# A change to a kernel

A Trainium2 kernel in Tile. Each change is traced through the code before it is run; then its result is given, and at the end why.

## The reference

~~~python
import jax, jax.numpy as jnp
from jax import lax
import numpy as np
D_MODEL = 1024
BATCH = 1
SEQ = 512
DEPTH = 2
CHUNK = 64
Q_BLOCK = 128
N_A_LAYERS = DEPTH // 2
N_B_LAYERS = DEPTH - N_A_LAYERS
CONV_WIDTH = 31
D_FF = 4 * D_MODEL
N_HEADS = 8
QK_NOPE_DIM = 128
QK_ROPE_DIM = 64
QK_HEAD_DIM = QK_NOPE_DIM + QK_ROPE_DIM
V_HEAD_DIM = 128
Q_LORA_RANK = 384
KV_LORA_RANK = 256
ROPE_BASE = 10000.0
RMS_EPS = 1e-6
LN_EPS = 1e-5
kernel_name = "yoco_conformer_conv_mla_hybrid"
def rms_norm(x, g):
    xf = x.astype(jnp.float32)
    y = xf * lax.rsqrt(jnp.mean(xf * xf, axis=-1, keepdims=True) + RMS_EPS)
    return (y * g.astype(jnp.float32)).astype(x.dtype)
def layer_norm(x, g, b):
    xf = x.astype(jnp.float32)
    mu = jnp.mean(xf, axis=-1, keepdims=True)
    xc = xf - mu
    var = jnp.mean(xc * xc, axis=-1, keepdims=True)
    y = xc * lax.rsqrt(var + LN_EPS) * g.astype(jnp.float32) + b.astype(jnp.float32)
    return y.astype(x.dtype)
def rope_tables(seq):
    inv = 1.0 / (ROPE_BASE ** (jnp.arange(0, QK_ROPE_DIM, 2, dtype=jnp.float32) / QK_ROPE_DIM))
    pos = jnp.arange(seq, dtype=jnp.float32)
    ang = pos[:, None] * inv[None, :]
    return jnp.cos(ang), jnp.sin(ang)
def apply_rope(x, cos, sin):
    xf = x.astype(jnp.float32)
    half = QK_ROPE_DIM // 2
    x1, x2 = xf[..., :half], xf[..., half:]
    out = jnp.concatenate([x1 * cos - x2 * sin, x1 * sin + x2 * cos], axis=-1)
    return out.astype(x.dtype)
def conformer_conv(h, w_pw1, b_pw1, w_dw, b_dw, ln_g, ln_b, w_pw2, b_pw2):
    u = h @ w_pw1 + b_pw1
    a, gate = jnp.split(u, 2, axis=-1)
    u = a * jax.nn.sigmoid(gate)
    u = jnp.pad(u, ((0, 0), (CONV_WIDTH - 1, 0), (0, 0)))
    u = lax.conv_general_dilated(u, w_dw[:, None, :], window_strides=(1,), padding='VALID',
                                 dimension_numbers=('NWC', 'WIO', 'NWC'),
                                 feature_group_count=D_MODEL) + b_dw
    u = jax.nn.silu(layer_norm(u, ln_g, ln_b))
    return u @ w_pw2 + b_pw2
def squared_relu_mlp(h, w1, w2):
    return jnp.square(jax.nn.relu(h @ w1)) @ w2
def mla_shared_kv(h, kv_in_g, w_dkv, kv_norm_g, w_kr, w_uk, w_uv, cos, sin):
    b, s, _ = h.shape
    hn = rms_norm(h, kv_in_g)
    c_kv = rms_norm(hn @ w_dkv, kv_norm_g)
    k_rope = apply_rope(hn @ w_kr, cos, sin)
    k_nope = (c_kv @ w_uk).reshape(b, s, N_HEADS, QK_NOPE_DIM)
    v = (c_kv @ w_uv).reshape(b, s, N_HEADS, V_HEAD_DIM)
    return k_nope, k_rope, v
def mla_attention(hn, w_dq, q_norm_g, w_uq, w_o, k_nope, k_rope, v, cos, sin):
    b, s, _ = hn.shape
    q = (rms_norm(hn @ w_dq, q_norm_g) @ w_uq).reshape(b, s, N_HEADS, QK_HEAD_DIM)
    q_nope = q[..., :QK_NOPE_DIM]
    q_rope = apply_rope(q[..., QK_NOPE_DIM:], cos[:, None, :], sin[:, None, :])
    scale = QK_HEAD_DIM ** -0.5
    key_chunk = jnp.arange(s) // CHUNK
    def block(i):
        start = i * Q_BLOCK
        qn = lax.dynamic_slice_in_dim(q_nope, start, Q_BLOCK, axis=1)
        qr = lax.dynamic_slice_in_dim(q_rope, start, Q_BLOCK, axis=1)
        sc = (jnp.einsum('bqhd,bkhd->bhqk', qn, k_nope, preferred_element_type=jnp.float32)
              + jnp.einsum('bqhr,bkr->bhqk', qr, k_rope, preferred_element_type=jnp.float32)) * scale
        q_chunk = (start + jnp.arange(Q_BLOCK)) // CHUNK
        mask = key_chunk[None, :] <= q_chunk[:, None]
        sc = jnp.where(mask[None, None], sc, -jnp.inf)
        p = jax.nn.softmax(sc, axis=-1).astype(v.dtype)
        return jnp.einsum('bhqk,bkhd->bqhd', p, v)
    o = lax.map(block, jnp.arange(s // Q_BLOCK))
    o = jnp.transpose(o, (1, 0, 2, 3, 4)).reshape(b, s, N_HEADS * V_HEAD_DIM)
    return o @ w_o
def setup_inputs(seed: int = 0) -> dict:
    key = jax.random.key(seed)
    ks = jax.random.split(key, 40)
    f32 = jnp.float32
    def nrm(k, shape, fan_in):
        return jax.random.normal(k, shape, f32) * (fan_in ** -0.5)
    def gain(k, shape):
        return 1.0 + 0.1 * jax.random.normal(k, shape, f32)
    def bias(k, shape):
        return 0.02 * jax.random.normal(k, shape, f32)
    D = D_MODEL
    return {
        "x": jax.random.normal(ks[0], (BATCH, SEQ, D), f32),
        "mix_pre_g": gain(ks[1], (DEPTH, D)),
        "mix_post_g": gain(ks[2], (DEPTH, D)),
        "ffn_pre_g": gain(ks[3], (DEPTH, D)),
        "ffn_post_g": gain(ks[4], (DEPTH, D)),
        "w_ff1": nrm(ks[5], (DEPTH, D, D_FF), D),
        "w_ff2": nrm(ks[6], (DEPTH, D_FF, D), D_FF),
        "conv_w_pw1": nrm(ks[7], (N_A_LAYERS, D, 2 * D), D),
        "conv_b_pw1": bias(ks[8], (N_A_LAYERS, 2 * D)),
        "conv_w_dw": nrm(ks[9], (N_A_LAYERS, CONV_WIDTH, D), CONV_WIDTH),
        "conv_b_dw": bias(ks[10], (N_A_LAYERS, D)),
        "conv_ln_g": gain(ks[11], (N_A_LAYERS, D)),
        "conv_ln_b": bias(ks[12], (N_A_LAYERS, D)),
        "conv_w_pw2": nrm(ks[13], (N_A_LAYERS, D, D), D),
        "conv_b_pw2": bias(ks[14], (N_A_LAYERS, D)),
        "mla_w_dq": nrm(ks[15], (N_B_LAYERS, D, Q_LORA_RANK), D),
        "mla_q_norm_g": gain(ks[16], (N_B_LAYERS, Q_LORA_RANK)),
        "mla_w_uq": nrm(ks[17], (N_B_LAYERS, Q_LORA_RANK, N_HEADS * QK_HEAD_DIM), Q_LORA_RANK),
        "mla_w_o": nrm(ks[18], (N_B_LAYERS, N_HEADS * V_HEAD_DIM, D), N_HEADS * V_HEAD_DIM),
        "kv_in_g": gain(ks[19], (D,)),
        "kv_w_dkv": nrm(ks[20], (D, KV_LORA_RANK), D),
        "kv_norm_g": gain(ks[21], (KV_LORA_RANK,)),
        "kv_w_kr": nrm(ks[22], (D, QK_ROPE_DIM), D),
        "kv_w_uk": nrm(ks[23], (KV_LORA_RANK, N_HEADS * QK_NOPE_DIM), KV_LORA_RANK),
        "kv_w_uv": nrm(ks[24], (KV_LORA_RANK, N_HEADS * V_HEAD_DIM), KV_LORA_RANK),
    }
def reference(x, mix_pre_g, mix_post_g, ffn_pre_g, ffn_post_g, w_ff1, w_ff2,
              conv_w_pw1, conv_b_pw1, conv_w_dw, conv_b_dw, conv_ln_g, conv_ln_b,
              conv_w_pw2, conv_b_pw2, mla_w_dq, mla_q_norm_g, mla_w_uq, mla_w_o,
              kv_in_g, kv_w_dkv, kv_norm_g, kv_w_kr, kv_w_uk, kv_w_uv):
    cos, sin = rope_tables(x.shape[1])
    h = x
    k_nope = k_rope = v = None
    for layer in range(DEPTH):
        if layer == N_A_LAYERS:
            k_nope, k_rope, v = mla_shared_kv(h, kv_in_g, kv_w_dkv, kv_norm_g, kv_w_kr,
                                              kv_w_uk, kv_w_uv, cos, sin)
        hn = rms_norm(h, mix_pre_g[layer])
        if layer < N_A_LAYERS:
            a = layer
            m = conformer_conv(hn, conv_w_pw1[a], conv_b_pw1[a], conv_w_dw[a], conv_b_dw[a],
                               conv_ln_g[a], conv_ln_b[a], conv_w_pw2[a], conv_b_pw2[a])
        else:
            bl = layer - N_A_LAYERS
            m = mla_attention(hn, mla_w_dq[bl], mla_q_norm_g[bl], mla_w_uq[bl], mla_w_o[bl],
                              k_nope, k_rope, v, cos, sin)
        h = h + rms_norm(m, mix_post_g[layer])
        f = squared_relu_mlp(rms_norm(h, ffn_pre_g[layer]), w_ff1[layer], w_ff2[layer])
        h = h + rms_norm(f, ffn_post_g[layer])
    return h
_drawn_inputs = setup_inputs
def setup_inputs(seed=0):
    import zlib
    import numpy as np
    out = dict(_drawn_inputs(seed))
    spreads = {}
    factors = {'conv_b_pw1': 2.948, 'conv_ln_b': 2.856, 'mla_q_norm_g': 3.893}
    for name, (base, spread) in spreads.items():
        noise = np.random.default_rng([zlib.crc32(name.encode()), seed]).standard_normal(out[name].shape)
        drawn = base * np.exp(spread * noise) if base else spread * noise
        out[name] = __import__('jax').numpy.asarray(drawn.astype(out[name].dtype))
    for name, factor in factors.items():
        out[name] = (out[name] * factor).astype(out[name].dtype)
    return out
~~~

## The kernel

This version passes the check below. Parts that the changes do not touch are left out, as marked.

~~~python
from contextlib import ExitStack
import concourse.bass as bass
import concourse.tile as tile
from concourse import mybir
from concourse.masks import make_identity
from concourse._compat import with_exitstack
F32 = mybir.dt.float32
F32R = mybir.dt.float32r
AF = mybir.ActivationFunctionType
ALU = mybir.AluOpType
PSUM = bass.MemoryType.PSUM
P = 128
T = 512
D = 1024
KT = D // P
TAPS = 31
PAD = TAPS - 1
NH = 8
RMS_EPS = 1e-6
LN_EPS = 1e-5
NEG = -1.0e30
FULL = (0, T)
HA = (0, T // 2)
HB = (T // 2, T // 2)
VEC = {}
# ... lines 26 to 36 left out
NVEC = _n
PROJECTIONS = {
# ... lines 39 to 50 left out
BLK = {}
_cols, _names = [], []
GAINS = {"dq": "mix_pre1", "dkv": "kvin_g", "kr": "kvin_g"}
def _blk(name, cols=1024):
    BLK[name] = len(_cols)
    _names.append(name)
    _cols.append(cols)
for _c in range(8):
    _blk(("pw1", _c))
# ... lines 60 to 62 left out
def _ff(layer):
    for q in range(4):
        for m in range(8):
            _blk(("ff1", layer, q, m))
        for m in range(8):
            _blk(("ff2", layer, q, m))
# ... lines 69 to 76 left out
        _blk(_key, {"uv": 512, "uqr": 384, "uq": 384, "uk": 256}[_key[0]])
for _m in range(8):
    _blk(("wo", _m))
_ff(1)
NBLK = len(_cols)
CONV = "VGVVTTTT"
R = 4
NJ = 9
GROUPS = P // 32
LN_ORDER = (0, 2, 1, 4, 3, 5, 6, 7)
T_BLOCKS = [c for c in range(KT) if CONV[c] == "T"]
CW_COLS = GROUPS * NJ * R
class View:
    def __init__(self, tile, path=()):
        self.tile, self.path = tile, path
    def _then(self, name, *a, **k):
        return View(self.tile, self.path + ((name, a, k),))
    def __getitem__(self, key):
        return self._then("__getitem__", key)
    def bitcast(self, dt):
        return self._then("bitcast", dt)
    def rearrange(self, pattern, **k):
        return self._then("rearrange", pattern, **k)
    def to_broadcast(self, shape):
        return self._then("to_broadcast", shape)
    def on(self, ap):
        for name, a, k in self.path:
            ap = getattr(ap, name)(*a, **k)
        return ap
class Tag:
    def __init__(self, pool, name, count, shape, fifo):
        self.pool, self.name, self.count, self.shape, self.fifo = pool, name, count, shape, fifo
        self.tiles = []
        self.model = self.make(f"{name}_", F32, 0)
    def make(self, name, dtype, place):
        return self.pool.tile(self.shape, dtype, tag=f"{self.name}{place}", name=name, bufs=1)
class Tile:
    def __init__(self, tag, dtype):
        self.tag, self.n, self.dtype = tag, len(tag.tiles), dtype
        self.users, self.live = [], []
        self.real = None
class Op:
    def __init__(self, n):
        self.n, self.ways = n, []
        self.succs, self.npreds, self.tiles = [], 0, []
    def choose(self, way):
        self.engine, self.method, self.args, self.kwargs, self.cost = way
class Engine:
    def __init__(self, program, name):
        self.program, self.name = program, name
    def __getattr__(self, method):
        return lambda *a, **k: self.program.record((self.name, method, a, k))
ENGINES = ("tensor", "vector", "scalar", "gpsimd", "sync")
SAME = {"tensor": 0.0, "vector": 130.0, "scalar": 130.0, "gpsimd": 100.0, "sync": 0.0}
OTHER = 190.0
FLEX = ("pw2", "uq", "uk", "uv", "uqr", "wo")
WSTEP = 512
TAPS_AFTER = {5: (4,), 7: (5, 6)}
VG = ("vector", "gpsimd")
HOLD, SLACK = -1.0, 1000.0
def _size(ap):
    n = 1
    for _, c in list(ap.ap)[1:]:
        n *= c
    return n
def _box(ap, whole):
    if whole:
        return (0, 1 << 30, 0, 1 << 30)
    dims = list(ap.ap)
    p0, c0 = divmod(ap.offset, dims[0][0])
    return (p0, p0 + dims[0][1], c0, c0 + 1 + sum((n - 1) * s for s, n in dims[1:]))
def _meet(a, b):
    return a[0] < b[1] and b[0] < a[1] and a[2] < b[3] and b[2] < a[3]
class Program:
    def __init__(self, nc):
        self.nc, self.ops = nc, []
        for e in ENGINES:
            setattr(self, e, Engine(self, e))
    def tile(self, tag, dtype=F32):
        t = Tile(tag, dtype)
        tag.tiles.append(t)
        return View(t)
    def model(self, view):
        t = view.tile
        return view.on(t.tag.model if t.dtype == F32 else t.tag.model.bitcast(t.dtype))
    def record(self, *ways):
        op = Op(len(self.ops))
        self.ops.append(op)
        for engine, method, args, kwargs in ways:
            outs, ins = [], []
            for i, a in enumerate(args):
                if isinstance(a, View):
                    (outs if i == 0 else ins).append(a)
            for k, a in kwargs.items():
                if isinstance(a, View):
                    (outs if k in ("out", "accum_out") else ins).append(a)
            aps = [self.model(v) for v in outs], [self.model(v) for v in ins]
            if not op.ways:
                for write, views in ((False, ins), (True, outs)):
                    for view, ap in zip(views, aps[0 if write else 1]):
                        self.touch(op, view.tile, write, _box(ap, ap.tensor.space != bass.MemoryType.SB))
            op.ways.append((engine, method, args, kwargs, self.cost(engine, method, kwargs, *aps)))
        op.choose(op.ways[0])
    def copy(self, out, in_, engines=("scalar", "vector")):
        ways = {
            "scalar": ("scalar", "activation", (out, in_, AF.Copy), {}),
            "vector": ("vector", "tensor_copy", (), {"out": out, "in_": in_}),
            "gpsimd": ("gpsimd", "tensor_copy", (), {"out": out, "in_": in_}),
        }
        self.record(*[ways[e] for e in engines])
    def square(self, out, in_, engines=("scalar", "vector")):
        ways = {"scalar": ("scalar", "activation", (out, in_, AF.Square), {})}
        for e in ("vector", "gpsimd"):
            ways[e] = (e, "tensor_tensor", (), {"out": out, "in0": in_, "in1": in_, "op": ALU.mult})
        self.record(*[ways[e] for e in engines])
    def binary(self, engines, **k):
        self.record(*[(e, "tensor_tensor", (), k) for e in engines])
    def touch(self, op, t, write, box):
        if not t.users or t.users[-1] is not op:
            t.users.append(op)
            op.tiles.append(t)
        keep = []
        for o, w, b in t.live:
            if (w or write) and o is not op and _meet(b, box):
                self.edge(o, op)
                inside = box[0] <= b[0] and b[1] <= box[1] and box[2] <= b[2] and b[3] <= box[3]
                if write and inside:
                    continue
            keep.append((o, w, b))
        keep.append((op, write, box))
        t.live = keep
    def edge(self, a, b):
        if a.succs and a.succs[-1] is b:
            return
        a.succs.append(b)
        b.npreds += 1
    def cost(self, engine, method, kwargs, outs, ins):
        n = max([_size(a) for a in outs + ins] or [1])
        if engine == "tensor":
            n = _size(outs[0])
            if ins[0].dtype == F32R:
                return 2.0 + max(107.0, n / 2.4)
            return 2.0 + max(214.0, n / 0.6)
        few = sum(_size(a) == 1 for a in ins) if n > 8 else 0
        psum = any(a.tensor.space == PSUM for a in outs + ins)
        if engine == "vector":
            wide = [a for a in ins if _size(a) > 1]
            rate = 1.042 if len(wide) > 1 or psum else 0.521
            return 68 + rate * n + 62 * few
        if engine == "scalar":
            if method == "dma_start":
                return 60.0
            few += "accum_out" in kwargs
            return (51 if psum else 94) + 0.833 * n + 93 * few
        if engine == "gpsimd":
            if method == "dma_start":
                return 1040.0
            return 150 + 2.1 * n if len(ins) > 1 else 36 + 0.84 * n
        return 450.0
    def arrival(self, op, end, state):
        if "dma" not in op.method:
            return end
        n = max(_size(self.model(v)) for v in list(op.args) + list(op.kwargs.values()) if isinstance(v, View))
        state[0] = max(state[0], end + 650) + n * 1.42
        return state[0] + 850
    def due(self, start):
        for op in reversed(self.ops):
            late = start[op.n] if op.engine == "tensor" else 1e12
            for s in op.succs + op.slot_succs:
                lat = SAME[op.engine] if s.engine == op.engine else OTHER
                late = min(late, s.due - lat - op.cost - (2000 if op.engine == "sync" else 0))
            op.due = late
            op.rank = op.n if op.engine == "tensor" else late
    def slots(self, tags):
        for op in self.ops:
            op.slot_succs = []
        for tag in tags:
            if not tag.fifo:
                continue
            order = sorted((t for t in tag.tiles if t.users), key=lambda t: t.users[0].n)
            for a, b in zip(order, order[tag.count:]):
                for u in a.users[-2:]:
                    u.slot_succs.append(b.users[0])
    def schedule(self, tags):
        from heapq import heappush, heappop
        for op in self.ops:
            op.left, op.at, op.done, op.held = op.npreds, 0.0, False, 0.0
        for tag in tags:
            tag.order = sorted((t for t in tag.tiles if t.users), key=lambda t: t.users[0].n)
            for i, t in enumerate(tag.order):
                t.rank, t.place, t.remaining, t.end = i, None, len(t.users), 0.0
            tag.free = [(0.0, p) for p in range(tag.count)]
            tag.low, tag.waiting = 0, []
        clock = dict.fromkeys(ENGINES, 0.0)
        future = {e: [] for e in ENGINES}
        avail = {e: [] for e in ENGINES}
        plan = {e: sorted((op for op in self.ops if op.ways[0][0] == e), key=lambda op: op.rank) for e in ENGINES}
        head = dict.fromkeys(ENGINES, 0)
        dma = [0.0]
        start = [0.0] * len(self.ops)
        sequence = []
        def earlier(tag, t):
            while tag.low < len(tag.order) and tag.order[tag.low].place is not None:
                tag.low += 1
            return sum(tag.order[i].place is None for i in range(tag.low, t.rank))
        def later(op, at):
            for way in op.ways:
                heappush(future[way[0]], (at, op.n, op))
        def wake(tag, now):
            for op in tag.waiting:
                later(op, now)
            tag.waiting = []
        def blocked(op, now):
            for t in op.tiles:
                if t.place is not None:
                    continue
                if len(t.tag.free) <= earlier(t.tag, t):
                    t.tag.waiting.append(op)
                    return True
                soon = min(t.tag.free)[0]
                if soon > now:
                    later(op, soon)
                    return True
            return False
        def better(op, e, cost, now):
            for f, _, _, _, c in op.ways:
                if f != e:
                    queue = sum(o.cost for _, _, o in avail[f] if not o.done and o is not op and o.rank < op.rank)
                    done = max(clock[f], now) + queue + c
                    if done < now + cost or (c > cost and done + SLACK < op.rank):
                        return True
            return False
        def urgent(op, e, cost, now):
            if op.held > HOLD:
                return False
            return any(
                at < now + cost - 100 and not o.done and o.rank + SLACK < op.rank for at, _, o in future[e]
            )
        for op in self.ops:
            if not op.left:
                later(op, 0.0)
        while len(sequence) < len(self.ops):
            best = None
            for e in ENGINES:
                if avail[e]:
                    t = clock[e]
                elif future[e]:
                    t = max(clock[e], future[e][0][0])
                else:
                    continue
                if best is None or t < best[0]:
                    best = (t, e)
            if best is None:
                raise RuntimeError("no order")
            now, e = best
            clock[e] = now
            while future[e] and future[e][0][0] <= now:
                _, _, op = heappop(future[e])
                if not op.done:
                    heappush(avail[e], (op.rank, op.n, op))
            op = None
            while avail[e]:
                _, _, o = heappop(avail[e])
                if o.done or blocked(o, now):
                    continue
                way = next(w for w in o.ways if w[0] == e)
                if len(o.ways) > 1 and better(o, e, way[4], now):
                    heappush(future[e], (now + 150, o.n, o))
                    continue
                if e != "tensor" and urgent(o, e, way[4], now):
                    o.held += 150
                    heappush(future[e], (now + 150, o.n, o))
                    continue
                op = o
                break
            if op is None:
                continue
            op.choose(way)
            op.done = True
            for t in op.tiles:
                if t.place is None:
                    t.place = min(t.tag.free)[1]
                    t.tag.free.remove(min(t.tag.free))
                    wake(t.tag, now)
            start[op.n] = now
            sequence.append((op, way))
            end = now + op.cost
            clock[e] = end
            there = self.arrival(op, end, dma)
            for t in op.tiles:
                t.end = max(t.end, there + OTHER)
                t.remaining -= 1
                if not t.remaining:
                    t.tag.free.append((t.end, t.place))
                    wake(t.tag, now)
            for s in op.succs:
                same = len(s.ways) == 1 and s.engine == e
                s.at = max(s.at, there + (SAME[e] if same else OTHER))
                s.left -= 1
                if not s.left:
                    later(s, s.at)
        return max(clock.values()), start, sequence
    def run(self, tags, rounds=8):
        self.slots(tags)
        pace, start = 0.0, [0.0] * len(self.ops)
        for op in self.ops:
            start[op.n] = pace
            if op.engine == "tensor":
                pace += op.cost
        best = None
        for _ in range(rounds):
            self.due(start)
            span, start, sequence = self.schedule(tags)
            if best is None or span < best[0]:
                self.start = start
                best = span, sequence, {t: t.place for tag in tags for t in tag.tiles}
        span, sequence, places = best
        self.span = span
        def real(a):
            if not isinstance(a, View):
                return a
            t = a.tile
            if t.real is None:
                t.real = t.tag.make(f"{t.tag.name}{t.n}", t.dtype, places[t])
            return a.on(t.real)
        for op, way in sequence:
            op.choose(way)
            self.issue(op, [real(a) for a in op.args], {k: real(a) for k, a in op.kwargs.items()})
    def issue(self, op, args, kwargs):
        return getattr(getattr(self.nc, op.engine), op.method)(*args, **kwargs)
@with_exitstack
def trunk(ctx: ExitStack, tc: tile.TileContext, xT, wts, vec, rope, cw, out):
    pool = ctx.enter_context(tc.tile_pool(name="sb", bufs=1))
    psum = ctx.enter_context(tc.tile_pool(name="ps", bufs=1, space=PSUM))
    dram = ctx.enter_context(tc.tile_pool(name="dram", bufs=1, space=bass.MemoryType.DRAM))
    nc = Program(tc.nc)
    tags = []
    def tag(name, n, shape, where=pool, fifo=False):
        tags.append(Tag(where, name, n, shape, fifo))
        return tags[-1]
    def one(name, shape):
        return nc.tile(tag(name, 1, shape))
    RAW = tag("raw", 3, [P, D], fifo=True)
    WH = tag("wh", 6, [P, D], fifo=True)
    WL = tag("wl", 6, [P, D], fifo=True)
    BIG = tag("big", 49, [P, T])
    TMP = tag("tmp", 8, [P, T])
    PR = tag("pr", 2, [P, T])
    MM = tag("mm", 6, [P, T], psum, fifo=True)
    BC = tag("bc", 2, [P, T], psum, fifo=True)
    STAT = tag("stat", 8, [P, 24])
    def big(dt=F32):
        return nc.tile(BIG, dt)
    def pair():
        return big(F32R), big(F32R)
    def tmp():
        return nc.tile(TMP)
    vt = one("vt", [P, NVEC])
    n = VEC["mix_pre0"] + KT
    nc.sync.dma_start(out=vt[:, :n], in_=vec[:, :n])
    nc.sync.dma_start(out=vt[:, n:], in_=vec[:, n:])
    warm = one("warm", [P, 1])
    nc.gpsimd.memset(warm, 0.0)
    nc.scalar.activation(warm, warm, AF.Copy)
    def v(name, j):
        o = VEC[name] + j
        return vt[:, o : o + 1]
    h = [one(f"h{k}", [P, T]) for k in range(KT)]
    for k in range(KT):
        nc.sync.dma_start(out=h[k], in_=xT[k])
    ident = one("ident", [P, P])
    nc.gpsimd.memset(ident, 0.0)
    nc.gpsimd.affine_select(
        out=ident, in_=ident, compare_op=ALU.not_equal, fill=1.0, base=0, pattern=[[-1, P]], channel_multiplier=1
    )
    cols = {}
    for dim in (D, 384, 256):
        cols[dim] = one(f"col{dim}", [P, 1])
        nc.gpsimd.memset(cols[dim], 1.0 / dim)
    meanmat = one("meanmat", [P, P])
    nc.gpsimd.memset(meanmat, 4.0 / D)
    blocks = {}
    def weight(key):
        while BLK[key] not in blocks:
            i = len(blocks)
            n = _cols[i]
            raw, hi, lo = nc.tile(RAW), nc.tile(WH, F32R), nc.tile(WL, F32R)
            step = 256 if i == 0 else n
            for o in range(0, n, step):
                nc.sync.dma_start(out=raw[:, o : o + step], in_=wts[i, :, o : o + step])
            if _names[i][0] in GAINS:
                for k in range(KT):
                    split_scaled(raw, v(GAINS[_names[i][0]], k), k * P, P, (hi, lo))
            else:
                step = 256 if i == 0 else min(n, WSTEP)
                for o in range(0, n, step):
                    split(raw, slice(o, o + step), (hi, lo), engines=VG if _names[i][0] in FLEX else VG[:1])
            blocks[i] = hi, lo
        return blocks[BLK[key]]
    def products(key, X, t0, n, nk=KT):
        hi, lo = weight(key)
        pt = nc.tile(MM)
        for k in range(nk):
            xh, xl = X[k]
            ks = slice(k * P, (k + 1) * P)
            for j, (a, b) in enumerate(((hi, xh), (hi, xl), (lo, xh))):
                nc.tensor.matmul(
                    pt[:, :n], lhsT=a[:, ks], rhs=b[:, t0 : t0 + n],
                    start=(k == 0 and j == 0), stop=(k == nk - 1 and j == 2),
                )
        return pt
    def split(src, s, dst, d=None, engines=("vector",)):
        d = s if d is None else d
        nc.scalar.activation(dst[0][:, d], src[:, s], AF.Copy)
        nc.binary(engines, out=dst[1][:, d], in0=src[:, s], in1=dst[0][:, d].bitcast(F32), op=ALU.subtract)
    def split_scaled(src, g, t0, n, dst):
        hi, lo = dst
        s = slice(t0, t0 + n)
        nc.scalar.activation(hi[:, s], src[:, s], AF.Copy, scale=g)
        nc.vector.scalar_tensor_tensor(
            out=lo[:, s], in0=src[:, s], scalar=g, in1=hi[:, s].bitcast(F32),
            op0=ALU.mult, op1=ALU.subtract,
        )
    def add_square(acc, src, s, first, eng):
        if first:
            nc.scalar.activation(acc[:, s], src[:, s], AF.Square)
        else:
            sq = tmp()
            nc.scalar.activation(sq[:, s], src[:, s], AF.Square)
            eng.tensor_tensor(out=acc[:, s], in0=acc[:, s], in1=sq[:, s], op=ALU.add)
    def rsqrt_tiny(st, var, nb):
        y, a = (st[:, 4 * j : 4 * j + nb] for j in (1, 2))
        I32 = mybir.dt.int32
        nc.vector.tensor_scalar(
            out=y.bitcast(I32), in0=var.bitcast(I32), scalar1=-0.5, scalar2=float(0x5F3759DF), op0=ALU.mult, op1=ALU.add
        )
        for _ in range(3):
            nc.vector.tensor_tensor(out=a, in0=y, in1=y, op=ALU.mult)
            nc.vector.scalar_tensor_tensor(out=a, in0=a, scalar=-0.5, in1=var, op0=ALU.mult, op1=ALU.mult)
            nc.vector.scalar_tensor_tensor(out=y, in0=a, scalar=1.5, in1=y, op0=ALU.add, op1=ALU.mult)
        return y
    def spread(r, t0, n, dst):
        bc = nc.tile(BC)
        for b in range(n // P):
            nc.tensor.matmul(
                bc[:, b * P : (b + 1) * P], lhsT=r[:, b : b + 1].to_broadcast([P, P]), rhs=ident, start=True, stop=True
            )
        nc.scalar.activation(dst[:, t0 : t0 + n], bc[:, :n], AF.Copy)
        return bc
    def sums(sm, o, src, t0, n, dim):
        for b in range(n // P):
            nc.tensor.matmul(
                sm[:, o + b : o + b + 1], lhsT=src[:, t0 + b * P : t0 + (b + 1) * P], rhs=cols[dim],
                start=True, stop=True,
            )
    def rsqrt_bc(acc, t0, n, dim, eps, dst):
        nb = n // P
        sm = nc.tile(BC)
        sums(sm, 0, acc, t0, n, dim)
        st = nc.tile(STAT)
        var = st[:, :nb]
        nc.vector.tensor_scalar(out=var, in0=sm[:, :nb], scalar1=eps, scalar2=None, op0=ALU.add)
        r = rsqrt_tiny(st, var, nb)
        spread(r, t0, n, dst)
        return r
    def residual(F, rho, g, t0, n):
        s = slice(t0, t0 + n)
        for m in range(KT):
            t = tmp()
            nc.vector.scalar_tensor_tensor(
                out=t[:, s], in0=F[m][:, s], scalar=v(g, m), in1=rho[:, s], op0=ALU.mult, op1=ALU.mult
            )
            nc.gpsimd.tensor_tensor(out=h[m][:, s], in0=h[m][:, s], in1=t[:, s], op=ALU.add)
            yield m
    def prenorm(X, g, acc, t0, n, m):
        if g is None:
            split(h[m], slice(t0, t0 + n), X[m])
        else:
            split_scaled(h[m], v(g, m), t0, n, X[m])
        add_square(acc, h[m], slice(t0, t0 + n), m == 0, nc.vector)
    def feed_forward(layer, X, r, F):
        for q in range(4):
            H = [pair() for _ in range(8)]
# ... lines 560 to 562 left out
            for m, (t0, n) in order:
# ... lines 564 to 566 left out
                nc.vector.scalar_tensor_tensor(
                    out=z[:, s], in0=pt[:, :n], scalar=0.0, in1=r[:, s], op0=ALU.max, op1=ALU.mult
                )
                nc.scalar.activation(H[m][0][:, s], z[:, s], AF.Square)
                zz = tmp()
                nc.gpsimd.tensor_tensor(out=zz[:, s], in0=z[:, s], in1=z[:, s], op=ALU.mult)
                nc.vector.tensor_tensor(
                    out=H[m][1][:, s], in0=zz[:, s], in1=H[m][0][:, s].bitcast(F32), op=ALU.subtract
# ... lines 575 to 587 left out
    def post_norm_groups(gen, F, rho_dst, on_half):
        acc = big()
        seen = {HA: 0, HB: 0}
        for m, (t0, n) in gen:
            add_square(acc, F[m], slice(t0, t0 + n), m == 0, nc.gpsimd if m < 6 else nc.vector)
            for t in (HA, HB):
                if (t0, n) == FULL or (t0, n) == t:
                    seen[t] += 1
                    if seen[t] == KT:
                        rsqrt_bc(acc, t[0], t[1], D, RMS_EPS, rho_dst)
                        on_half(t)
    X = [pair() for _ in range(KT)]
# ... lines 600 to 602 left out
    for k in range(KT):
        add_square(acc, h[k], slice(0, T), k == 0, nc.gpsimd)
    CO = [None] * KT
    UU = [one(f"uu{j}", [P, GROUPS, T // R + 8]) for j in range(3)]
    for uu in UU:
        nc.gpsimd.memset(uu[:, :, :8], 0.0)
    delta = one("delta", [P, 32])
    nc.gpsimd.tensor_tensor(out=delta, in0=ident[:, 0:32], in1=ident[:, 32:64], op=ALU.add)
    for j in (2, 3):
        nc.gpsimd.tensor_tensor(out=delta, in0=delta, in1=ident[:, 32 * j : 32 * j + 32], op=ALU.add)
    cwt = one("cwt", [P, len(T_BLOCKS), CW_COLS])
    nc.sync.dma_start(out=cwt, in_=cw)
    M = T // R
    DEALT = tag("dealt", 2, [P, R, M], dram)
    def w_dw(c, d):
        return v("w_dw", c * TAPS + PAD - d)
    def taps_vector(c, u):
        a0, a1 = big(), big()
        nc.scalar.activation(a0, u, AF.Identity, scale=w_dw(c, 0), bias=v("b_dw", c))
        nc.gpsimd.memset(a1[:, 0:1], 0.0)
        nc.scalar.activation(a1[:, 1:], u[:, : T - 1], AF.Copy, scale=w_dw(c, 1))
        for d in range(2, TAPS):
            a = (a0, a1)[d % 2]
            nc.vector.scalar_tensor_tensor(
                out=a[:, d:], in0=u[:, : T - d], scalar=w_dw(c, d), in1=a[:, d:], op0=ALU.mult, op1=ALU.add
            )
        CO[c] = a0
        nc.vector.tensor_tensor(out=a0, in0=a0, in1=a1, op=ALU.add)
    def taps_gpsimd(c, u):
        CO[c] = big()
        nc.scalar.activation(CO[c], u, AF.Identity, scale=w_dw(c, 0), bias=v("b_dw", c))
        for d in range(1, TAPS):
            pr = nc.tile(PR)
            nc.scalar.activation(pr[:, d:], u[:, : T - d], AF.Copy, scale=w_dw(c, d))
            nc.gpsimd.tensor_tensor(out=CO[c][:, d:], in0=CO[c][:, d:], in1=pr[:, d:], op=ALU.add)
    toeplitz = {}
    def build_toeplitz(n):
        toeplitz[n] = [big() for _ in range(GROUPS * NJ // 4)]
        for q, w in enumerate(toeplitz[n]):
            nc.gpsimd.tensor_tensor(
                out=w.rearrange("p (a b) -> p a b", b=32),
                in0=delta[:, None, :].to_broadcast([P, 16, 32]),
                in1=cwt[:, n, 16 * q : 16 * q + 16, None].to_broadcast([P, 16, 32]),
                op=ALU.mult,
            )
    def deal_tokens(c, up):
        uu = UU[T_BLOCKS.index(c) % 3]
        dr = nc.tile(DEALT)
        nc.sync.dma_start(out=dr.rearrange("p r m -> p (r m)"), in_=up)
        for r in range(R):
            nc.sync.dma_start(
                out=uu[32 * r : 32 * r + 32, :, 8:], in_=dr[:, r, :].rearrange("(g c) m -> c g m", g=GROUPS)
            )
    def taps_tensor(c, K=None):
# ... lines 657 to 660 left out
        pts = [nc.tile(MM) for _ in range(2 if K is None else 4)]
        for g in range(GROUPS):
            pt, o = pts[g % len(pts)], g * M
            for j in range(NJ):
                q = g * NJ + j
                nc.tensor.matmul(
                    pt[:, o : o + M],
                    lhsT=toeplitz[n][q // 4][:, (q % 4) * P : (q % 4 + 1) * P],
# ... lines 669 to 671 left out
        for g in range(GROUPS):
            for r in range(R):
                rows = slice(32 * r, 32 * r + 32)
                dst = dealt[32 * g : 32 * g + 32, r, :]
                src, bias = pts[g % len(pts)][rows, g * M : (g + 1) * M], v("b_dw_t", c * GROUPS + g)[rows]
                if K is None:
                    nc.scalar.activation(dst, src, AF.Identity, bias=bias)
                else:
# ... lines 680 to 685 left out
    for c in range(KT):
        pa, pg = (products(("pw1", j), X, 0, T) for j in (c, 8 + c))
        for j in TAPS_AFTER.get(c, ()):
            taps_tensor(j)
            n = T_BLOCKS.index(j) + 2
            if n < len(T_BLOCKS):
                build_toeplitz(n)
        if c == 0:
# ... lines 694 to 714 left out
        if c == LN_ORDER[1] + 3:
            Kp = nc.tile(BC)
            for j in LN_ORDER[:2]:
                nc.tensor.matmul(Kp, lhsT=meanmat, rhs=CO[j], start=(j == LN_ORDER[0]), stop=(j == LN_ORDER[1]))
            K = big()
            nc.scalar.activation(K, Kp, AF.Copy)
    acc, last = big(), LN_ORDER[-1]
    sm = nc.tile(BC)
    xs = None
    for n, c in enumerate(LN_ORDER[:-1]):
        nc.vector.tensor_tensor(out=CO[c], in0=CO[c], in1=K, op=ALU.subtract)
        add_square(acc, CO[c], slice(0, T), n == 0, nc.gpsimd)
        if n == 2:
            xs = CO[c]
        elif n > 2:
            xt = big()
            nc.gpsimd.tensor_tensor(out=xt, in0=xs, in1=CO[c], op=ALU.add)
            xs = xt
    taps_tensor(last, K)
    sq = tmp()
    nc.scalar.activation(sq, CO[last], AF.Square)
    parts = [(o, a, b) for o, a in ((0, xs), (4, acc), (0, CO[last]), (4, sq)) for b in range(4)]
    for n, (o, a, b) in enumerate(parts):
        nc.tensor.matmul(
            sm[:, o + b : o + b + 1], lhsT=a[:, b * P : (b + 1) * P], rhs=cols[D],
            start=(n == 0), stop=(n == len(parts) - 1),
        )
    st = nc.tile(STAT)
# ... lines 743 to 750 left out
    Y = [pair() for _ in range(KT)]
# ... lines 752 to 761 left out
    def skewed(name, X):
        for m in range(4):
            yield m, FULL, products((name, m), X, 0, T)
        for t in (HA, HB):
            for m in range(4, 8):
                yield m, t, products((name, m), X, *t)
    def pw2(MF):
        for m, (t0, n), pt in skewed("pw2", Y):
            nc.scalar.activation(MF[m][:, t0 : t0 + n], pt[:, :n], AF.Identity, bias=v("b_pw2", m))
            yield m, (t0, n)
    def mixer_out(layer, gen):
        MF = [big() for _ in range(KT)]
        rho, accn, rn = big(), big(), big()
        Xn = [pair() for _ in range(KT)]
        def on_half(t):
            for m in residual(MF, rho, f"mix_post{layer}", *t):
                prenorm(Xn, f"ffn_pre{layer}", accn, *t, m)
            rsqrt_bc(accn, *t, D, RMS_EPS, rn)
        post_norm_groups(gen(MF), MF, rho, on_half)
        return Xn, rn
    Xn, rn = mixer_out(0, pw2)
    F = [big() for _ in range(KT)]
    rho, accn, r1 = big(), big(), big()
    XH = [pair() for _ in range(KT)]
    r1t = {}
    def on_half(t):
        for m in residual(F, rho, "ffn_post0", *t):
            prenorm(XH, None, accn, *t, m)
        r1t[t] = rsqrt_bc(accn, *t, D, RMS_EPS, r1)
    post_norm_groups(feed_forward(0, Xn, rn, F), F, rho, on_half)
    CKV = [pair() for _ in range(2)]
    CQ = [pair() for _ in range(3)]
    KR = pair()
    def latent(name, g, dst, t, dim):
# ... lines 796 to 799 left out
        raw = []
        for m in range(len(dst)):
            pt = products((name, m), XH, t0, n)
            a = big()
            nc.scalar.activation(a[:, s], pt[:, :n], AF.Copy)
            add_square(acc, a, s, m == 0, nc.vector)
            raw.append(a)
        sm = nc.tile(BC)
        sums(sm, 0, acc, t0, n, dim)
        st = nc.tile(STAT)
# ... lines 810 to 825 left out
    nc.sync.dma_start(out=rope_s, in_=rope[:, 1, :])
    nc.gpsimd.memset(mask, 0.0)
    nc.gpsimd.memset(mask[0:64, T - 64 :], NEG)
    def rotate(pt, n, s, r=None):
        a, b = big(), big()
        for j in (0, 64):
            for x, y in ((j, j + 32), (j + 32, j)):
                nc.scalar.activation(b[x : x + 32, s], pt[y : y + 32, :n], AF.Copy)
        nc.vector.tensor_tensor(out=a[:, s], in0=pt[:, :n], in1=rope_c[:, s], op=ALU.mult)
        nc.gpsimd.tensor_tensor(out=b[:, s], in0=b[:, s], in1=rope_s[:, s], op=ALU.mult)
        nc.gpsimd.tensor_tensor(out=a[:, s], in0=a[:, s], in1=b[:, s], op=ALU.add)
        if r is not None:
            nc.gpsimd.tensor_tensor(out=a[:, s], in0=a[:, s], in1=r[:, s], op=ALU.mult)
        return a
    for t in (HA, HB):
# ... lines 841 to 844 left out
    O = [pair() for _ in range(KT)]
    scale = float(192**-0.5)
    ALL = slice(0, T)
    V, QR, KN, QN, PN = {}, {}, {}, {}, {}
    def values(pr):
        hi, lo = weight(("uv", pr))
        V[pr] = [pair() for _ in range(2)]
        for tb in range(4):
            pt = nc.tile(MM)
            ts = slice(tb * P, (tb + 1) * P)
            for k in range(2):
                ws = slice(k * 256, (k + 1) * 256)
                for j, (a, b) in enumerate(((CKV[k][0], hi), (CKV[k][0], lo), (CKV[k][1], hi))):
                    nc.tensor.matmul(
                        pt[:, :256], lhsT=a[:, ts], rhs=b[:, ws],
                        start=(k == 0 and j == 0), stop=(k == 1 and j == 2),
                    )
            split(pt, slice(0, 256), V[pr][tb // 2], slice(256 * (tb % 2), 256 * (tb % 2) + 256))
    def rotary(pr):
        a = rotate(products(("uqr", pr), CQ, 0, T, nk=3), T, ALL)
        for j in range(2):
            q = QR[2 * pr + j] = big(F32R)
            mine, other = slice(64 * j, 64 * j + 64), slice(64 - 64 * j, 128 - 64 * j)
            nc.scalar.activation(q[mine], a[mine], AF.Copy)
            nc.binary(VG, out=q[other], in0=a[mine], in1=q[mine].bitcast(F32), op=ALU.subtract)
    def keys(hd):
        KN[hd] = pair()
        split(products(("uk", hd), CKV, 0, T, nk=2), ALL, KN[hd])
    def queries(hd):
        QN[hd] = pair()
        split(products(("uq", hd), CQ, 0, T, nk=3), ALL, QN[hd])
    def scores(hd, half):
# ... lines 877 to 879 left out
        for i in (2 * half, 2 * half + 1):
# ... lines 881 to 883 left out
            sc = nc.tile(MM)
            seq = [(qn[a][:, qs], kn[b][:, ks]) for a, b in ((0, 0), (0, 1), (1, 0))]
            seq += [(qr[:, qs], KR[0][:, ks]), (qr[rs, qs], KR[1][rs, ks])]
            for j, (a, b) in enumerate(seq):
                nc.tensor.matmul(sc[:, ks], lhsT=a, rhs=b, start=(j == 0), stop=(j == len(seq) - 1))
            st = nc.tile(STAT)
            S = big()
            nc.vector.tensor_tensor_reduce(
                out=S[:, ks], in0=sc[:, ks], in1=mask[:, T - nkey :], scale=-scale, scalar=-NEG,
                op0=ALU.add, op1=ALU.min, accum_out=st[:, 0:1],
            )
            nc.scalar.activation(S[:, ks], S[:, ks], AF.Exp, scale=-1.0, bias=st[:, 0:1], accum_out=st[:, 2:3])
            nc.vector.reciprocal(out=st[:, 3:4], in_=st[:, 2:3])
            nc.vector.tensor_scalar(out=S[:, ks], in0=S[:, ks], scalar1=st[:, 3:4], scalar2=None, op0=ALU.mult)
            PN[hd, half].append(S)
    def transposed(hd, half):
        Pn = PN.pop((hd, half))
        PT = []
        for jj in range(half + 1):
            tr = nc.tile(BC)
            o = 0
            for j in (2 * jj, 2 * jj + 1):
                for i2 in range(2):
                    if j <= 2 * half + i2:
                        nc.tensor.transpose(tr[:, o : o + P], Pn[i2][:, j * P : (j + 1) * P], ident)
                        o += P
            PT.append(pair())
            split(tr, slice(0, o), PT[jj])
        return PT
    def attend(hd, half, PT):
        po = nc.tile(MM)
        seq = []
        for j in range(2 * half + 2):
# ... lines 917 to 920 left out
            for a, b in ((0, 0), (0, 1), (1, 0)):
                seq.append((out_s, V[hd // 2][j // 2][a][:, vo : vo + P], PT[j // 2][b][:, in_s]))
        seq = seq[:1] + seq[-3:] + seq[1:-3]
        for n, (out_s, a, b) in enumerate(seq):
            nc.tensor.matmul(po[:, out_s], lhsT=a, rhs=b, start=(n == 0), stop=(n == len(seq) - 1))
        split(po, slice(0, 256), O[hd], slice(half * 256, half * 256 + 256))
    def project(u):
        for kind, n in PROJECTIONS.get(u, ()):
            {"uqr": rotary, "uv": values, "uk": keys, "uq": queries}[kind](n)
# ... lines 930 to 933 left out
    for n, unit in enumerate(units):
        PT = transposed(*unit)
        project(n)
        if n + 2 < len(units):
            scores(*units[n + 2])
        attend(*unit, PT)
    def wo(MF):
        for m, (t0, n), pt in skewed("wo", O):
            nc.scalar.activation(MF[m][:, t0 : t0 + n], pt[:, :n], AF.Copy)
            yield m, (t0, n)
    Xn, rn = mixer_out(1, wo)
    F = [big() for _ in range(KT)]
    rho = big()
    def finish(t):
        s = slice(t[0], t[0] + t[1])
        for m in residual(F, rho, "ffn_post1", *t):
            nc.sync.dma_start(out=out[m, :, s], in_=h[m][:, s])
# ... lines 951 to 953 left out
def _tiles(w, cols):
    import numpy as np
    w = w[:, cols]
    k = w.shape[0] // P
    return np.ascontiguousarray(w.reshape(k, P, -1).transpose(1, 0, 2)).reshape(P, -1)
def _layout(i):
    import numpy as np
    wts = np.zeros((NBLK, P, 1024), np.float32)
    def put(key, *parts):
        a = np.concatenate(parts, axis=1)
        wts[BLK[key], :, : a.shape[1]] = a
    def m128(m):
        return slice(m * P, (m + 1) * P)
# ... lines 967 to 990 left out
    def vput(name, a):
        a = np.asarray(a).reshape(-1, P).T
        vec[:, VEC[name] : VEC[name] + a.shape[1]] = a
# ... lines 994 to 1003 left out
    vec[:, VEC["b_dw_t"] :] = np.tile(i["conv_b_dw"][0].reshape(-1, 32).T, (R, 1))
# ... lines 1005 to 1016 left out
    )
    cw = np.zeros((R, 32, len(T_BLOCKS), GROUPS, NJ, R), np.float32)
    w_dw = i["conv_w_dw"][0]
    for n, c in enumerate(T_BLOCKS):
# ... lines 1021 to 1029 left out
    return {
        "xT": xT, "wts": wts, "vec": vec, "rope": np.ascontiguousarray(rope),
        "cw": cw.reshape(P, len(T_BLOCKS), CW_COLS),
    }
def kernel(**inputs):
    import numpy as np
    import concourse.bacc as bacc
    from concourse.bass_utils import run_bass_kernel_spmd
    arrays = _layout({k: np.asarray(a) for k, a in inputs.items()})
    nc = bacc.Bacc("TRN2", target_bir_lowering=False, num_devices=1)
    args = [
        nc.dram_tensor(n, a.shape, mybir.dt.from_np(a.dtype), kind="ExternalInput").ap()
        for n, a in arrays.items()
    ]
    o = nc.dram_tensor("out", (KT, P, T), F32, kind="ExternalOutput").ap()
    with tile.TileContext(nc) as tc:
        trunk(tc, *args, o)
    r = run_bass_kernel_spmd(nc, [arrays], core_ids=[0])
    return np.ascontiguousarray(r.results[0]["out"].reshape(D, T).T).reshape(1, T, D)
~~~

## The check

Each version is built for the chip and then run in the instruction-level simulator with its race detector on. The run must end, and the outputs must be finite and agree with the reference within bounds. A version can fail by a data race, a semaphore race, a deadlock, NaN or inf, wrong values, a read of memory that it has not written, or a refusal by the build. The simulator fills memory that was never written with NaN and refuses most reads of bytes that still belong to an earlier tile. Tile gives a tile its slot at its first write; tiles of one tag take their slots in the order in which the code first writes them, while other ready work may be reordered; a deadlock over slots is found when the kernel is built.

## Change 1, to the kernel above

~~~diff
--- before.py
+++ after.py
@@ -120,6 +120,7 @@
         self.n, self.ways = n, []
         self.succs, self.npreds, self.tiles = [], 0, []
     def choose(self, way):
+        self.way = way
         self.engine, self.method, self.args, self.kwargs, self.cost = way
 class Engine:
     def __init__(self, program, name):
@@ -129,6 +130,7 @@
 ENGINES = ("tensor", "vector", "scalar", "gpsimd", "sync")
 SAME = {"tensor": 0.0, "vector": 130.0, "scalar": 130.0, "gpsimd": 100.0, "sync": 0.0}
 OTHER = 190.0
+FILL = 216.0
 FLEX = ("pw2", "uq", "uk", "uv", "uqr", "wo")
 WSTEP = 512
 TAPS_AFTER = {5: (4,), 7: (5, 6)}
@@ -149,7 +151,7 @@
     return a[0] < b[1] and b[0] < a[1] and a[2] < b[3] and b[2] < a[3]
 class Program:
     def __init__(self, nc):
-        self.nc, self.ops = nc, []
+        self.nc, self.ops, self.filler = nc, [], None
         for e in ENGINES:
             setattr(self, e, Engine(self, e))
     def tile(self, tag, dtype=F32):
@@ -177,6 +179,7 @@
                         self.touch(op, view.tile, write, _box(ap, ap.tensor.space != bass.MemoryType.SB))
             op.ways.append((engine, method, args, kwargs, self.cost(engine, method, kwargs, *aps)))
         op.choose(op.ways[0])
+        return op
     def copy(self, out, in_, engines=("scalar", "vector")):
         ways = {
             "scalar": ("scalar", "activation", (out, in_, AF.Copy), {}),
@@ -256,7 +259,8 @@
             order = sorted((t for t in tag.tiles if t.users), key=lambda t: t.users[0].n)
             for a, b in zip(order, order[tag.count:]):
                 for u in a.users[-2:]:
-                    u.slot_succs.append(b.users[0])
+                    if u.n < b.users[0].n:
+                        u.slot_succs.append(b.users[0])
     def schedule(self, tags):
         from heapq import heappush, heappop
         for op in self.ops:
@@ -315,7 +319,8 @@
         for op in self.ops:
             if not op.left:
                 later(op, 0.0)
-        while len(sequence) < len(self.ops):
+        left, pace = len(self.ops), 0.0
+        while left:
             best = None
             for e in ENGINES:
                 if avail[e]:
@@ -353,15 +358,25 @@
                 continue
             op.choose(way)
             op.done = True
+            if e == "tensor" and self.filler and now - pace > 2 * FILL:
+                t = op.args[0].tile
+                if t.place is None:
+                    since = max(pace, min(t.tag.free)[0], self.filler[0].end + OTHER)
+                    for _ in range(int((now - since - 60) / FILL)):
+                        way = ("tensor", "matmul", (View(t)[:, :P],), self.filler[1])
+                        sequence.append((None, way))
             for t in op.tiles:
                 if t.place is None:
                     t.place = min(t.tag.free)[1]
                     t.tag.free.remove(min(t.tag.free))
                     wake(t.tag, now)
             start[op.n] = now
-            sequence.append((op, way))
-            end = now + op.cost
+            sequence.append((op, op.way))
+            end = op.end = now + op.cost
             clock[e] = end
+            left -= 1
+            if e == "tensor":
+                pace = end
             there = self.arrival(op, end, dma)
             for t in op.tiles:
                 t.end = max(t.end, there + OTHER)
@@ -399,11 +414,13 @@
             if t.real is None:
                 t.real = t.tag.make(f"{t.tag.name}{t.n}", t.dtype, places[t])
             return a.on(t.real)
-        for op, way in sequence:
-            op.choose(way)
-            self.issue(op, [real(a) for a in op.args], {k: real(a) for k, a in op.kwargs.items()})
-    def issue(self, op, args, kwargs):
-        return getattr(getattr(self.nc, op.engine), op.method)(*args, **kwargs)
+        for op, (engine, method, args, kwargs, *_) in sequence:
+            self.issue(
+                op, getattr(getattr(self.nc, engine), method),
+                [real(a) for a in args], {k: real(a) for k, a in kwargs.items()},
+            )
+    def issue(self, op, f, args, kwargs):
+        return f(*args, **kwargs)
 @with_exitstack
 def trunk(ctx: ExitStack, tc: tile.TileContext, xT, wts, vec, rope, cw, out):
     pool = ctx.enter_context(tc.tile_pool(name="sb", bufs=1))
@@ -446,9 +463,10 @@
         nc.sync.dma_start(out=h[k], in_=xT[k])
     ident = one("ident", [P, P])
     nc.gpsimd.memset(ident, 0.0)
-    nc.gpsimd.affine_select(
+    done = nc.gpsimd.affine_select(
         out=ident, in_=ident, compare_op=ALU.not_equal, fill=1.0, base=0, pattern=[[-1, P]], channel_multiplier=1
     )
+    nc.filler = done, {"lhsT": ident, "rhs": ident, "start": True, "stop": True}
     cols = {}
     for dim in (D, 384, 256):
         cols[dim] = one(f"col{dim}", [P, 1])
~~~

### Trace

**Step 1. Hunks in order.**
- `choose` stores the chosen tuple in `self.way`.
- `FILL = 216.0` is a new module constant, in ns.
- `Program.__init__` adds `self.filler`, None at first.
- `record` returns its `Op`, so `Engine.__getattr__`'s lambda returns it as well.
- `slots` adds an edge only if `u.n < b.users[0].n`.
- `schedule` counts `left` down in place of the length of `sequence`, and keeps `pace`, the end of the last tensor op.
- A new block appends matmuls into `View(t)[:, :P]` of tags `mm` and `bc` in PSUM, reading `ident`; entries carry `op.way`, and `op.end` is set.
- `run` unpacks the way tuple, and `issue` takes a bound method.
- `trunk` keeps the `affine_select` op and sets `nc.filler`.

**Step 2. The plumbing of tuples.** A real way has five members `(engine, method, args, kwargs, cost)`; a filler way has four. The loop `for op, (engine, method, args, kwargs, *_) in sequence` takes both. The filler loop overwrites the local `way`, so could a real op be emitted with the filler's tuple? The append is `sequence.append((op, op.way))`, and `op.choose(way)` ran before the filler loop, so `op.way` is the real one. The next round re-chooses and builds a fresh `sequence` list; tuples already in an older list do not change. Op `None` reaches only `issue`, which ignores it.

**Step 3. Loop end.** With fillers in `sequence`, its length no longer counts ops. `left` starts at `len(self.ops)` and falls by one per real op, so the loop ends after the last real op exactly as before.

**Step 4. `slots`.** Does the new condition drop a needed edge? `due` walks `reversed(self.ops)` and reads `s.due`. An edge to a smaller `n` would have read an attribute not yet set in the first round. The earlier version built, and its recording order is unchanged, so no such edge existed and none is dropped. These edges set priorities only in any case; slot safety is in `blocked`.

**Step 5. What a filler writes.** `t = op.args[0].tile` for a tensor op: every printed matmul and transpose passes its output as the first positional argument, a View on `mm` or `bc`. The tile is [128, 512] fp32, 2048 bytes per partition, one bank; `[:, :P]` is 512 bytes of it. The operands are `ident` [128,128] fp32 for both `lhsT` and `rhs`, and the output is 128x128. Legal: `spread` already has fp32 `ident` as `rhs`, and the output is fp32 PSUM.

**Step 6. Which slot, and who held it?** The block runs with `t.place is None`, that is, before the op that first touches `t`. At that point `blocked` has returned False, so the tag has a free place with time at most `now`. The place is then set right after, from `min(t.tag.free)`. Emission is later: `real` calls `t.tag.make(..., places[t])`, so the filler creates the tile under the very tag its real ops use. A place enters `tag.free` only when `t.remaining` is zero, so all users of the former tile stand earlier in `sequence`. The filler is therefore emitted after them, and Tile makes this first write wait for their release. No former reader is overtaken.

**Step 7. Can early slot capture make a cycle?** Each place has its own tag with `bufs=1`. The filler sits directly before the real first writer in `sequence`, so the order of first writes per tag is unchanged. It waits for readers emitted earlier and for `ident`, and nothing earlier waits for `t`. If other work moves between the filler and the op, the place is held only against tiles emitted later. No cycle follows.

**Step 8. Does identity data leak into results?** Take `products`: several fillers leave the identity in columns 0..127 with written bits set. The first real matmul has `start=(k == 0 and j == 0)`, true. The Trainium skill's PSUM page says such a matmul clears the bits over the whole 2 KiB bank for the quadrants written, and overwrites. For n=512 all is replaced. In `sums`, each one-column matmul has start true and the reader takes only `sm[:, :nb]`. The combined `parts` group starts at n=0; later columns find clear bits and overwrite, and column re-use at 0 and 4 then adds. `spread` and `transposed` overwrite what is read. `scores` starts at j=0, and `attend` at n=0. The start flags of `taps_tensor` are left out; whatever its first matmul needed before, an inherited bank state already required a start there.

**Step 9. Order of filler and first real op.** Both are on TensorE and write one bank. The TensorE page says matmuls start and complete in program order. The PSUM page warns about different row tiles writing one bank. The filler contracts over 128 rows, and the printed first ops do too: even in `scores` the first member is `(qn, kn)`, not the 64-row `qr[rs]`. Program's `touch` treats PSUM as a whole box, so the first recorded user stays first. Readers follow a real write and inherit its wait.

**Step 10. Is `ident` written before the first filler reads it?** `touch` never sees fillers, so does anything order them? In `schedule`, `self.filler[0].end` must exist, and `done` must precede in `sequence`. Time zero on gpsimd: the ready work is constant memsets, about 37 ns for small ones, 143 for `ident` and `meanmat`, some 466 for `mask`; together under about 2 µs. `affine_select` costs 143 and waits only on the `ident` memset plus 100. `urgent` cannot hold it, as `op.held > HOLD` is 0 > -1. The first tensor op needs `vt`, `h[0]` and a weight block: 450 issue, 650, transfer of 512*1.42, 850, with several DMAs in line, then a scalar split. That is beyond 3 µs. The engine with the earliest time is always served first, so `done` enters `sequence` before. `end` is thus set in the same round, not stale. At emission Tile sees the read of `ident` after its write and adds the semaphore.

**Step 11. Counts.** First gap: `pace` 0, `since` at `done.end + 190`; perhaps ten fillers. A short remainder makes `int` zero or negative, and `range` is empty. A middle trip, with the tile already placed, emits none. At the last unit the same test applies. No SBUF or PSUM tile is added, because `t` already existed.

**Step 12. Forecast.** The riskiest new access is the filler's write into a re-used PSUM place. It is closed by the append to `tag.free` only at `not t.remaining`, with Tile's release wait, and by start on the first real matmul. The reading of `ident` is closed by simulated time order. No printed line leads to a fault, so the version is expected to pass, with the hidden `taps_tensor` flags as a small remainder.

Verdict before the run: it passes the check (chance of passing: 90 in 100).

### Result

The version passed the check.

## Why change 1 passed

A near version produced NaN or inf:

~~~text
output 0 (1, 512, 1024): relative error nan (under 2e-2 is asked for); farthest at (0, 0, 256): nan for -1.0609955787658691; 458752 of 524288 elements are not finite
~~~

From that version to this one:

~~~diff
--- before.py
+++ after.py
@@ -320,5 +320,6 @@
             if not op.left:
                 later(op, 0.0)
-        while len(sequence) < len(self.ops):
+        left, pace = len(self.ops), 0.0
+        while left:
             best = None
             for e in ENGINES:
@@ -334,5 +335,5 @@
                 raise RuntimeError("no order")
             now, e = best
-            last, clock[e] = clock[e], now
+            clock[e] = now
             while future[e] and future[e][0][0] <= now:
                 _, _, op = heappop(future[e])
@@ -358,8 +359,8 @@
             op.choose(way)
             op.done = True
-            if e == "tensor" and self.filler and now - last > 2 * FILL:
+            if e == "tensor" and self.filler and now - pace > 2 * FILL:
                 t = op.args[0].tile
                 if t.place is None:
-                    since = max(last, min(t.tag.free)[0], self.filler[0].end + OTHER)
+                    since = max(pace, min(t.tag.free)[0], self.filler[0].end + OTHER)
                     for _ in range(int((now - since - 60) / FILL)):
                         way = ("tensor", "matmul", (View(t)[:, :P],), self.filler[1])
@@ -374,4 +375,7 @@
             end = op.end = now + op.cost
             clock[e] = end
+            left -= 1
+            if e == "tensor":
+                pace = end
             there = self.arrival(op, end, dma)
             for t in op.tiles:
~~~

The easiest place to break is the scheduler's own end test, because the change puts entries in `sequence` that are not ops: `sequence.append((None, way))`. The old condition `len(sequence) < len(self.ops)` counts each filler as a finished op, so the loop would stop one real op early for every filler.

This version sets `left, pace = len(self.ops), 0.0`, loops on `while left:` and lowers `left` only beside a real op, so every recorded op reaches `run` and is issued.

The near version kept the old condition. Its 458752 non-finite elements leave 65536 finite. A store in `finish`, `out[m, :, s]`, covers 128 x 256 = 32768 elements, so two of sixteen landed. The place that the message names as farthest, feature 256 at token 0, is block `m` = 2 of the first half, so the two were likely blocks 0 and 1 of `HA`. The other fourteen were never issued, and the simulator shows unwritten memory as NaN.

The rule comes from the code; the NaN fill comes from the check. The swap of `last` for `pace` only changes how many fillers are placed. The fillers' identity data is harmless where the first matmul has `start` set: the Trainium skill's PSUM page says that clears the bank's written bits and overwrites.

On a chip. No chip run of this version is shown, and a pass in the simulator leaves that open.

The trace in hindsight. The forecast was right. Step 3 decided it: the length of `sequence` no longer counts ops, and `left` "falls by one per real op". Steps 6, 8 and 10 close the other real risks: slot reuse, identity data under the accumulators, and the read of `ident`.



Step 8 rested on the left-out start flags of `taps_tensor`, and "perhaps ten fillers" in step 11 is a guess. The pass settles, for this simulator run, the doubts over those flags, a slot cycle and the order of `ident`'s write before the fillers. The trace named no fault.

To carry over. When a scheduler's output list gains entries that are not scheduled ops, check every loop condition or count that took the list's length for the number of finished ops; an early exit silently drops the last stores.
